# A change to a kernel

A Trainium2 kernel in raw Bass. Each change is traced through the code before it is run; then its result is given, and at the end why.

## The inputs

From the reference program:

~~~python
D_MODEL = 1024
BATCH = 1
SEQ = 1024
DEPTH = 2
DEC_BATCH = 8
DEC_SEQ = 16
PAST_LEN = 1024
CHUNK = 64
N_A = DEPTH // 2
N_B = DEPTH - N_A
HGRN_EXPAND = 128
A_WIDTH = D_MODEL
A_HEADS = A_WIDTH // HGRN_EXPAND
A_DK = HGRN_EXPAND
A_DV = A_WIDTH // A_HEADS
B_HEADS = 16
Q_LORA = 512
KV_LORA = 256
NOPE_DIM = 128
ROPE_DIM = 64
B_DV = 128
B_WIDTH = B_HEADS * B_DV
Q_BLOCK = 128
ROPE_BASE = 10000.0
EPS = 1e-6
NEG_INF = -1e30
ATTN_SCALE = (NOPE_DIM + ROPE_DIM) ** -0.5
ALPHA = (2 * DEPTH) ** 0.25
BETA = (8 * DEPTH) ** -0.25
kernel_name = 'hybrid_hgrn2_mla_yoco_stream_step'
_drawn_inputs = setup_inputs
def setup_inputs(seed: int = 0) -> dict:
    key = jax.random.key(seed)
    ks = jax.random.split(key, 20)
    nrm = lambda k, shp, s: jax.random.normal(k, shp, jnp.float32) * s
    return {
        'x_prompt': nrm(ks[0], (BATCH, SEQ, D_MODEL), 1.0),
        'x_sample': nrm(ks[1], (DEC_BATCH, DEC_SEQ, D_MODEL), 1.0),
        'state_hgrn': nrm(ks[2], (N_A, DEC_BATCH, A_HEADS, A_DK, A_DV), 0.5),
        'cache_ckv': nrm(ks[3], (DEC_BATCH, PAST_LEN, KV_LORA), 1.0),
        'cache_krope': nrm(ks[4], (DEC_BATCH, PAST_LEN, ROPE_DIM), 1.0),
        'w_in_a': nrm(ks[5], (N_A, D_MODEL, 4 * A_WIDTH), D_MODEL ** -0.5),
        'lb_gamma': nrm(ks[6], (N_A + 1, A_WIDTH), 0.1),
        'a_norm_g': 1.0 + nrm(ks[7], (N_A, A_DV), 0.02),
        'w_out_a': nrm(ks[8], (N_A, A_WIDTH, D_MODEL), BETA * A_WIDTH ** -0.5),
        'w_dkv': nrm(ks[9], (D_MODEL, KV_LORA + ROPE_DIM), D_MODEL ** -0.5),
        'kv_norm_g': 1.0 + nrm(ks[10], (KV_LORA,), 0.02),
        'w_uk': nrm(ks[11], (KV_LORA, B_HEADS, NOPE_DIM), KV_LORA ** -0.5),
        'w_uv': nrm(ks[12], (KV_LORA, B_HEADS, B_DV), KV_LORA ** -0.5),
        'w_in_b': nrm(ks[13], (N_B, D_MODEL, Q_LORA + B_WIDTH), D_MODEL ** -0.5),
        'q_norm_g': 1.0 + nrm(ks[14], (N_B, Q_LORA), 0.02),
        'w_uq': nrm(ks[15], (N_B, Q_LORA, B_HEADS * (NOPE_DIM + ROPE_DIM)), Q_LORA ** -0.5),
        'w_out_b': nrm(ks[16], (N_B, B_WIDTH, D_MODEL), BETA * B_WIDTH ** -0.5),
        'ln_g': 1.0 + nrm(ks[17], (DEPTH, D_MODEL), 0.02),
        'ln_b': nrm(ks[18], (DEPTH, D_MODEL), 0.02),
    }
def setup_inputs(seed=0):
    import zlib
    import numpy as np
    out = dict(_drawn_inputs(seed))
    spreads = {}
    factors = {'cache_ckv': 5.324,
     'cache_krope': 8.0,
     'a_norm_g': 8.0,
     'kv_norm_g': 2.73,
     'w_uk': 3.165,
     'q_norm_g': 8.0,
     'w_uq': 2.881}
    for name, (base, spread) in spreads.items():
        noise = np.random.default_rng([zlib.crc32(name.encode()), seed]).standard_normal(out[name].shape)
        drawn = base * np.exp(spread * noise) if base else spread * noise
        out[name] = jnp.asarray(drawn.astype(out[name].dtype))
    for name, factor in factors.items():
        out[name] = (out[name] * factor).astype(out[name].dtype)
    return out
~~~

## The kernel

This version passes the check below. Parts that the changes do not touch are left out, as marked.

~~~python
from contextlib import ExitStack
import numpy as np
import concourse.bass as bass
from concourse import mybir
F32 = mybir.dt.float32
F32R = mybir.dt.float32r
I32 = mybir.dt.int32
ACT = mybir.ActivationFunctionType
ALU = mybir.AluOpType
AX = mybir.AxisListType
P = 128
D = 1024
KD = D // P
SEQ, NSEQ, SLEN, PAST = 1024, 8, 16, 1024
T = SEQ + NSEQ * SLEN
NT = T // P
NPB = SEQ // P
TG = 384
# ... lines 19 to 22 left out
HEADS, QL, KVL, RD, NOPE, DV = 16, 512, 256, 64, 128, 128
# ... lines 24 to 28 left out
BANK = 512
def flat(ap):
    return ap.rearrange("p a b -> p (a b)")
# ... lines 32 to 68 left out
    def sb(self, name, shape, dt=F32):
# ... lines 70 to 72 left out
    def sem(self, name):
        self.sems.append(self.nc.alloc_semaphore(name))
        return self.sems[-1]
    def kept_sem(self, name):
        return self.nc.alloc_semaphore(name)
def round_high(nc, high, x):
    return nc.scalar.activation(high, x, ACT.Identity)
def round_low(nc, low, x, high):
    return nc.vector.tensor_tensor(low, x, high.bitcast(F32), ALU.subtract)
# ... lines 82 to 91 left out
    def take(self, name, shape, dt=F32):
        n = 4
        for s in shape:
            n *= s
        return self.nc.alloc_sbuf_tensor_at(name, [P] + list(shape), dt, offset=self.reserve(n))
    def reserve(self, n):
        n = (n + 31) // 32 * 32
        region = next(r for r in self.regions if r[0] + n <= r[1])
        region[0] += n
        return region[0] - n
FEW = 2816
STAGE = 4 * 2 * QD + 4 * 2 * P
EARLY = 6
# ... lines 105 to 132 left out
    gh, gl, _ = shared.tile_of(t)
    for h in range(2):
        cols = slice(h * BANK, (h + 1) * BANK)
        mm = product(nc, bank[:, h], (gh[:, i], gl[:, i]), (shared.w_h[i][:, cols], shared.w_l[i][:, cols]), i == 0, i == KD - 1)
# ... lines 137 to 153 left out
        first = Arena(nc, (sh.base, sh.base + 6 * KD * P * 4))
# ... lines 155 to 173 left out
        late = 2 * EARLY * P * 4
# ... lines 175 to 198 left out
        final_stored, og_stored = m.sem("a_final_stored"), m.sem("a_og_stored")
        prep = m.sem("a_prep")
        zeroed = m.sem("a_zeroed")
# ... lines 202 to 221 left out
        block = ctx.enter_context(nc.Block())
# ... lines 223 to 476 left out
            def high(h, c):
                act.wait_ge(w_loaded[c % 2], h * 32 + 16 * (c // 2 + 1))
                if not (isinstance(h, int) and h == 0 and c < 2):
                    act.wait_ge(proj_done, h * 4 + (c - 1))
                round_high(nc, w_h[c % 2][:], w_raw[c % 2][:]).then_inc(wh_ready, 1)
# ... lines 482 to 636 left out
            def low(h, c):
                dve.wait_ge(wh_ready, h * 4 + c + 1)
                round_low(nc, w_l[c % 2][:], w_raw[c % 2][:], w_h[c % 2][:]).then_inc(wl_ready, 1)
# ... lines 640 to 669 left out
                def scores(n):
                    dve.wait_ge(zeroed, 5)
                    dve.wait_ge(pe_did[f"C{n}"], h)
                    nc.vector.copy_predicated(flat(sct[:]), mask_p[:], bank(f"C{n}")).then_inc(out_of[f"C{n}"], 1)
# ... lines 674 to 700 left out
                def normed(n):
                    w = 4 if n < 2 else 1
                    dve.wait_ge(rs_step, h * 6 + (2 * n - 4))
                    nc.vector.tensor_tensor(on[:, 0:w], osb[:, 0:w], rs[:, 0:w].rearrange("p (a o) -> p a o", o=1).broadcast_to([P, w, P]), ALU.mult).then_inc(on_ready, 1)
# ... lines 705 to 823 left out
KEPT = 2 * 4 * T + 2 * 2 * SEQ + 2 * SEQ
# ... lines 825 to 827 left out
def middle_programs(nc, k, m, kept_at, heads):
# ... lines 829 to 835 left out
    def row(x, t):
        return d[x][bass.ds(t, 1)].rearrange("o t d -> (o t) d")
# ... lines 838 to 845 left out
    k.ct_h, k.ct_l = kept.take("ct_h", [2, SEQ], F32R), kept.take("ct_l", [2, SEQ], F32R)
# ... lines 847 to 866 left out
    c_raw = Arena(nc, (kvw_at - 2 * KD * P * 4, kvw_at)).take("m_c_raw", [2, KD, P])
# ... lines 868 to 876 left out
    late = Arena(nc, (stage_at + STAGE * 4, acts_at), (kept_at + 4 * KEPT, kept_at + size))
    sg = late.take("m_sg", [2, T])
    sums = late.take("m_sums", [T])
    rs_row = late.take("m_rs_row", [T])
    rt = late.take("m_rt", [2, 2, half])
    sq = late.take("m_sq", [KVL])
    cn = late.take("m_cn", [2, KVL])
    krn = late.take("m_krn", [2, 2, RD])
    kvg = late.take("m_kvg", [KVL])
    bank = k.bank
    def py(t):
        b = (4, 0, 2, 6)[t] if t < 4 else (0, 2)[t % 2]
        return bank[:, b:b + 2]
# ... lines 890 to 898 left out
    ln_loaded, const_loaded = m.kept_sem("m_ln_loaded"), m.kept_sem("m_const_loaded")
# ... lines 900 to 905 stand in the diff
     ss_done, ms9_ready, rs9_ready, rep_ready, spread, spread_out, cq_scaled, cq_high, cq_low,
     kv_done, kms_done, krs_step, c_ready, rope_step, kr_ready, turned_k, th_k, tl_k) = (
# ... lines 908 to 912 left out
    block = Programs()
    def columns_free(eng, i):
        if i < NCQ:
            eng.wait_ge(cq_out, i + 1)
        else:
            eng.wait_ge(gate_out, i - NCQ + 1)
    def gates_stored(eng):
        for s in gate_stored:
            eng.wait_ge(s, 16 * (HEADS // 2))
# ... lines 922 to 928 stand in the diff
            if i >= 2:
                sp.wait_ge(c_done, i - 1)
            sp.dma_start(c_raw[:, i % 2], w_cols[:, :, i * P:(i + 1) * P]).then_inc(c_loaded[i % 2], 16)
        def load_pair(t):
            raw, n = sh.pair_of(t)[2], 2 if t < NT - 1 else 1
            dst = raw[:].rearrange("p h a t -> p h (a t)") if n == 2 else raw[:, :, 0]
# ... lines 935 to 960 left out
        for i in range(NCOL):
# ... lines 962 to 964 left out
            if j >= 0:
# ... lines 966 to 970 left out
# ... lines 971 to 978 stand in the diff
    def _(pool):
# ... lines 980 to 1113 left out
    def _(act):
# ... lines 1115 to 1165 left out
        def spread_copy(n, tiles, b):
            act.wait_ge(spread, n + 1)
            nc.scalar.copy(rs_row[:, tiles.start * P:tiles.stop * P], bank[:, b, 0:len(tiles) * P]).then_inc(spread_out, 1)
# ... lines 1169 to 1174 stand in the diff
            column_tile(i)
        for j in range(HEADS):
# ... lines 1177 to 1185 left out
            before, now = behind_gate(j)
# ... lines 1187 to 1197 left out
    def _(dve):
# ... lines 1199 to 1304 left out
        for j in range(HEADS):
            column_tile(NCQ + j)
            if j == 0:
# ... lines 1308 to 1310 left out
                nc.vector.tensor_copy(sums[:].rearrange("p (a b) -> p a b", a=NT), rs9[:].rearrange("p (a o) -> p a o", o=1).broadcast_to([P, NT, P])).then_inc(rep_ready, 1)
            if 4 <= j < 4 + NCQ:
                low_latent(j - 4)
# ... lines 1314 to 1320 stand in the diff
            if 12 <= j < 15:
                heads.split_low(dve, 2 * (j - 12))
                heads.split_low(dve, 2 * (j - 12) + 1)
    def bank_free(pe, b):
        if b < 3:
            pe.wait_ge(gate_out, HEADS - 1)
# ... lines 1327 to 1333 stand in the diff
    block.w_loaded, block.x_loaded, block.stored = w_loaded, x_loaded, stored
    block.S = dict(wh_ready=wh_ready, wl_ready=wl_ready, first_high=first_high, first_low=first_low, gh_ready=gh_ready, gl_ready=gl_ready,
                   y_done=y_done, sum_done=sum_done, stats_done=stats_done, mv_done=mv_done, rstd_step=rstd_step,
                   x_ready=x_ready, gain_done=gain_done)
    return block
PAIRS = HEADS // 2
QB = SEQ // P
GQ = 2 * P
ORDER = [(0, 0), (0, 2), (0, 1), (0, 3), (1, 0), (1, 2), (1, 1), (1, 3)]
NG = len(ORDER)
# ... lines 1344 to 1363 left out
BESIDE = {0: ("KB0", 0), 1: ("QB0", 0), 2: ("KB1", 0), 3: ("QB1", 0), 4: ("QB2", 0), 6: ("QL", 0),
# ... lines 1365 to 1372 stand in the diff
    return FIRST_PLACE[s] if first and s in FIRST_PLACE else PLACE.get(s, 1)
PIECES = [2 * QD] * 4 + [2 * GQ] * 2
WPARTS = len(PIECES)
def heads_programs(nc, k, m, kept_at):
    d = k.d
    block = Programs()
    ends = nc.sbuf_top + 2 * KD * T * 4
    size = 2 * KD * D * 4
    block.weights_at = weights_at = kept_at + size + FEW + 4 * KD * P * 4
    block.stage_at = stage_at = weights_at + 2 * STAGE * 4
# ... lines 1383 to 1394 left out
    block.tables_at = stage_at + STAGE * 4 + 8 * T
    qs = big.take("h_qs", [2, P])
    qn_h, qn_l = big.take("h_qn_h", [2, T], F32R), big.take("h_qn_l", [2, T], F32R)
    kt_h, kt_l = big.take("h_kt_h", [2, SEQ], F32R), big.take("h_kt_l", [2, SEQ], F32R)
# ... lines 1399 to 1405 left out
    bank = k.bank
    names = ("uq_loaded ukv_loaded wh_ready wl_ready table_loaded proj_done proj_high proj_out rope_cos rope_moved rope_sin rope_sum rq_high rq_out s_done masked max_done "
             "exp_done inv_done scale_go p_ready t_done t_high t_out pv_done o_out ql_stored qr_stored qs_ready").split()
    S = {n: m.sem("h_" + n) for n in names}
# ... lines 1410 to 1414 left out
    og_stored = [m.sem(f"h_og_stored{i}") for i in range(2)]
# ... lines 1416 to 1430 left out
        return max(i for i, (uu, _, _) in enumerate(TSTEPS) if uu == u) + 1
# ... lines 1432 to 1435 left out
        at = (0, 3 * TG, PB * SEQ - 3 * TG)[tg] + i * TG
# ... lines 1437 to 1451 left out
        for dst, src in ((uk, "w_uk"), (uv, "w_uv")):
# ... lines 1453 to 1457 left out
    block.load_first, block.load_table = load_first, load_table
# ... lines 1459 to 1511 left out
    def _(pe):
# ... lines 1513 to 1560 left out
        def scores(pr, u, first=False):
# ... lines 1562 to 1579 left out
        def turn(pr, u):
            e, qb, g = place_of(u)
            pe.wait_ge(S["p_ready"], pr * UNITS + u + 1)
            for i, (uu, place, w) in enumerate(TSTEPS):
                if uu != u:
                    continue
                if i >= TB:
                    pe.wait_ge(S["t_out"], pr * len(TSTEPS) + i - TB + 1)
                else:
                    pe.wait_ge(S["proj_out"], pr * NP + STEP[("V1", "V2", "V3")[i]] + 1)
                for j in range(w):
                    key = 2 * g + 1 - (place + j)
                    mm = nc.tensor.transpose(bank[:, 4 + i % TB, j * P:j * P + P], p[:, u % PB, key * P:(key + 1) * P], k.ident[:])
                mm.then_inc(S["t_done"], 1)
        def values(pr, G, first):
            e, g = ORDER[G]
            pe.wait_ge(S["t_out"], pr * len(TSTEPS) + last_turn(G // 2 * 4 + 2 + G % 2))
            if G == 0:
                pe.wait_ge(S["proj_out"], pr * NP + STEP["V3"] + 1)
            if G == 0 and first:
                k.bank_free(pe, 7)
            else:
                pe.wait_ge(S["o_out"], pr * NG + G)
            nb = 2 * (g + 1)
            order = [*range(1, nb), 0]
            for i in order:
                b, cols = nb - 1 - i, slice(e * P, e * P + P)
                q = slice(0 if i else P, GQ)
                mm = product(nc, value_out(G)[:, q], (v_h[:, b, cols], v_l[:, b, cols]),
                             (pt_h[G % 2][:, i, q], pt_l[G % 2][:, i, q]), i == 1, i == order[-1])
            mm.then_inc(S["pv_done"], 1)
        for s in FIRST_PROJ[:7]:
            proj(0, s, True)
        def body(pr, first, last):
# ... lines 1614 to 1620 left out
            scores(pr, 2)
            for u in range(UNITS):
# ... lines 1623 to 1630 stand in the diff
                    values(pr, u // 4 * 2 - 2 + u % 2, first)
                turn(pr, u)
# ... lines 1633 to 1640 stand in the diff
        if i == 0:
# ... lines 1642 to 1648 left out
    def _(act):
# ... lines 1650 to 1821 left out
            nc.vector.tensor_tensor(x, value_out(G), x, ALU.mult).then_inc(S["o_out"], 1)
# ... lines 1823 to 1891 left out
    def bank_free(pe, b):
        if b == 1:
            pe.wait_ge(S["proj_out"], PAIRS * NP)
        elif b < 4:
            pe.wait_ge(S["exp_done"], PAIRS * UNITS - 1 + b // 2)
        elif b < 7:
            pe.wait_ge(S["t_out"], PAIRS * len(TSTEPS))
        else:
            pe.wait_ge(S["o_out"], PAIRS * NG)
    block.bank_free = bank_free
    block.S, block.og_stored = S, og_stored
    block.split_high = lambda act, i: split_high(act, 0, i)
    block.split_low = lambda dve, i: split_low(dve, 0, i)
    return block
KB = PAST // P
KS = PAST + SLEN
# ... lines 1908 to 1915 stand in the diff
    block = Programs()
    kr_at = kept_at + 4 * (KEPT - 2 * SEQ)
    tables_end = heads.tables_at + 8 * T
    ends = nc.sbuf_top + 2 * KD * T * 4
    early = Arena(nc, (kept_at, kr_at))
    late = Arena(nc, (tables_end, ends), (kr_at, heads.weights_at))
    beside = Arena(nc, (heads.tables_at - 8 * T, heads.tables_at))
    spare = Arena(nc, (heads.weights_at, heads.stage_at - 2 * GQ * 4))
    ct_h, ct_l, kt_h, kt_l = [None] * 2, [None] * 2, [None] * 2, [None] * 2
    block.first_rows_at = kept_at
# ... lines 1926 to 1932 stand in the diff
    qr_raw = Arena(nc, (heads.tables_at, tables_end)).take("s_qr_raw", [HEADS, P])
    c_raw = [k.stage[:, 0:(KB + 1) * KVL].rearrange("p (j e) -> p j e", e=KVL), c_raw1[:]]
    c_h, c_l = late.take("s_c_h", [2, KB + 1, KVL], F32R), late.take("s_c_l", [2, KB + 1, KVL], F32R)
    block.middle_at = late.regions[0][0]
# ... lines 1937 to 1942 stand in the diff
    gate = Arena(nc, (heads.tables_at, tables_end)).take("s_gate", [HEADS, P])
    mx = late.take("s_mx", [2, 1])
    rsum = late.take("s_rsum", [2, 1])
# ... lines 1946 to 1966 stand in the diff
        with eng.Fori(1, NSEQ // 2 - 1) as pair:
            body(pair * 2, 0, False, False)
# ... lines 1969 to 2005 stand in the diff
# ... lines 2006 to 2009 left out
    def store_values(sp):
        for j in range(4):
            sp.wait_ge(S["uv_out"], j + 1)
# ... lines 2013 to 2019 stand in the diff
            nc.gpsimd.memset(x.bitcast(F32), 0.0).then_inc(S["zeroed"], 1)
    block.zero_loads, block.zero_keys = zero_loads, zero_keys
    @block.gpsimd
    def _(pool):
        pool.wait_ge(heads.S["pv_done"], PAIRS * NG)
        pool.wait_ge(heads.S["o_out"], PAIRS * NG)
# ... lines 2026 to 2057 stand in the diff
            b = turn_bank(pe, n, at)
            pe.wait_ge(S["p_ready"], i * 2 + (1 if j < 2 else 2))
            if j < 4:
                for x in range(4):
                    s = (4 * (j % 2) + x) * P
                    mm = nc.tensor.transpose(b[:, x * P:x * P + P], p[:, j // 2, s:s + P], k.ident[:])
            else:
                for x in range(2):
# ... lines 2066 to 2083 stand in the diff
                if qt == 0 and c == 0 and not (isinstance(i, int) and i < 2):
                    pe.wait_ge(S["o_out"], i - 1)
                out, kc = bank[:, 3 * qt + c, 0:KC], slice(c * KC, (c + 1) * KC)
                for a in range(2):
                    product(nc, out, (q_h[:, par, a, q], q_l[:, par, a, q]), (ct_h[par][:, a, kc], ct_l[par][:, a, kc]), a == 0, False)
                nc.tensor.matmul(out, rq[:, par, q], kt_l[par][:, kc], start=False, stop=False)
                mm = nc.tensor.matmul(out, rq[:, par, q], kt_h[par][:, kc], start=False, stop=True)
# ... lines 2091 to 2102 stand in the diff
                a = n // 3
                for s in range(n % 3 * 3, n % 3 * 3 + 3):
                    mm = product(nc, bank[:, 0, a * QS:a * QS + QS], (c_h[:, par, s, a * P:a * P + P], c_l[:, par, s, a * P:a * P + P]),
# ... lines 2106 to 2149 stand in the diff
            for a in range(2):
                mm = nc.tensor.matmul(bank[:, 6 + j % 2, h % 4 * P:h % 4 * P + P], uv[:, a, h * DV:h * DV + DV], olat[:, a, h], start=a == 0, stop=a == 1)
        mm.then_inc(S["uv_done"], 1)
    block.project_values = project_values
    def step_columns(i):
        return slice(i * SLEN, i * SLEN + SLEN) if isinstance(i, int) else bass.ds(i * SLEN, SLEN)
    def q_high(act, i, par):
        if not (isinstance(i, int) and i < 2):
            act.wait_ge(S["s_done"], i * 2 - 2)
        cols = step_columns(i)
# ... lines 2160 to 2176 stand in the diff
            if not (isinstance(i, int) and i < 2):
                act.wait_ge(S["o_done"], i - 1)
        part = slice(n * (KB + 1) // NCP, (n + 1) * (KB + 1) // NCP)
        round_high(nc, c_h[:, par, part], c_raw[par][:, part]).then_inc(S["ch_ready"], 1)
    block.cache_high = cache_high
    def first_queries_high(act):
# ... lines 2183 to 2201 stand in the diff
            act.wait_ge(S["t_done"], n + 1)
# ... lines 2203 to 2206 left out
            o.then_inc(S["t_high"], 1)
# ... lines 2208 to 2216 stand in the diff
            act.wait_ge(S["inv_done"], i * 2 + qt + 1)
            nc.scalar.activation(p[:, qt], p[:, qt], ACT.Identity, scale=rsum[:, qt]).then_inc(S["p_ready"], 1)
        def result(i):
# ... lines 2220 to 2222 left out
            o.then_inc(S["o_out"], 1)
# ... lines 2224 to 2264 stand in the diff
                result(i - 1)
# ... lines 2266 to 2275 stand in the diff
        return nc.vector.scalar_tensor_tensor(out=out, in0=x, scalar=SCALE, in1=high.bitcast(F32), op0=ALU.mult, op1=ALU.subtract)
    def q_low(dve, i, par):
        dve.wait_ge(S["qh_ready"], i + 1)
        cols = step_columns(i)
        for a in range(2):
            v = lambda x: x[:, par, a].rearrange("p (h l) -> p h l", h=HEADS)
# ... lines 2282 to 2299 stand in the diff
        round_low(nc, c_l[:, par, part], c_raw[par][:, part], c_h[:, par, part]).then_inc(S["cl_ready"], 1)
    block.cache_low = cache_low
    def first_queries_low(dve):
# ... lines 2303 to 2319 stand in the diff
                to = (slice(None), slice(4 * (j % 2), 4 * (j % 2) + 4), slice(j // 2 * P, j // 2 * P + P))
                o = round_low(nc, pt_l[to], b.rearrange("p (a q) -> p a q", a=4), pt_h[to])
            else:
                o = round_low(nc, pt_l[0:SLEN, KB], b[0:SLEN, 0:2 * P], pt_h[0:SLEN, KB])
            o.then_inc(S["t_out"], 1)
# ... lines 2325 to 2331 left out
        def inverted(i, qt):
            dve.wait_ge(S["exp_done"], i * 2 + qt + 1)
            nc.vector.reciprocal(rsum[:, qt], rsum[:, qt]).then_inc(S["inv_done"], 1)
        def body(i, par, first, last):
# ... lines 2336 to 2381 stand in the diff
            dve.wait_ge(S["uv_done"], j + 1)
            g = flat(gate[:, 4 * j:4 * j + 4])
            nc.vector.tensor_tensor(g, bank[:, 6 + j % 2], g, ALU.mult).then_inc(S["uv_out"], 1)
    block.gate_values = gate_values
    block.S = S
    block.spare_at, block.late_at, block.kr_at = heads.weights_at, tables_end, kr_at
    return block
def output_programs(nc, k, m, kept_at, middle, heads, samples):
# ... lines 2390 to 2393 left out
    def row(x, t):
        return d[x][t]
    block = Programs()
    ends = nc.sbuf_top + 2 * KD * T * 4
    w_bytes, g_bytes = 8 * D, 8 * GP * first_tiles * P
    first = Arena(nc, (kept_at, samples.kr_at), (heads.stage_at, heads.stage_at + 4 * STAGE))
# ... lines 2400 to 2403 left out
        at = arena.reserve(size)
        both = nc.alloc_sbuf_tensor_at(name, [P, 2] + shape, F32R, offset=at)
        raw = nc.alloc_sbuf_tensor_at(name + "_raw", [P] + shape, F32, offset=at + size // 2)
# ... lines 2407 to 2420 left out
    bank = k.bank
# ... lines 2422 to 2491 left out
        cols = slice(h * BANK, (h + 1) * BANK)
        gh, gl, _ = g[kt // GP]
        wh, wl, _ = w[kt]
# ... lines 2495 to 2578 left out
        for par in range(2):
# ... lines 2580 to 2641 left out
                last.then_inc(gl_ready, 1)
# ... lines 2643 to 2654 stand in the diff
    k = Kept()
# ... lines 2656 to 2658 left out
    with nc.sbuf_tensor("ident", [P, P], F32) as k.ident, nc.psum_tensor("ps", [P, 8, BANK], F32) as k.bank:
        with ExitStack() as low:
            with ExitStack() as acts:
# ... lines 2662 to 2664 left out
                with ExitStack() as ctx:
# ... lines 2666 to 2697 left out
                    def _(dve):
# ... lines 2699 to 2702 left out
def kernel(**inputs):
    import concourse.bacc as bacc
    from concourse.bass_utils import run_bass_kernel_spmd
# ... lines 2706 to 2711 stand in the diff
    d.update({n: nc.dram_tensor(n, list(s), F32, kind="Internal").ap() for n, s in SCRATCH.items()})
# ... lines 2713 to 2717 left out
~~~

## The check

Each version is built for the chip and then run in the instruction-level simulator with its race detector on. The run must end, and the outputs must be finite and agree with the reference within bounds. A version can fail by a data race, a semaphore race, a deadlock, NaN or inf, wrong values, a read of memory that it has not written, or a refusal by the build. The simulator fills memory that was never written with NaN and refuses most reads of bytes that still belong to an earlier tile.

## Change 1, to the kernel above

~~~diff
--- before.py
+++ after.py
@@ -900,6 +900,7 @@
     c_loaded = [m.sem(f"m_c_loaded{i}") for i in range(2)]
     gate_stored = [m.sem(f"m_gate_stored{i}") for i in range(2)]
     kv_stored = [m.sem(f"m_kv_stored{i}") for i in range(2)]
+    own_stored = m.sem("m_own_stored")
     (first_high, first_low, wh_ready, wl_ready, gh_ready, gl_ready, y_done, sum_done, stats_done, mv_done, rstd_step,
      x_ready, turned, th_done, tl_done, const_set, gain_done,
      ch_ready, cl_ready, c_done, cq_out, sums_step, sig_done, gate_out, kv_loaded, kvh_ready, kvl_ready,
@@ -922,7 +923,7 @@
     k.gates_stored = gates_stored
     def behind_gate(j):
         t = j - 3
-        return (t - 1 if 0 <= t - 1 < NPB else None), (t if 0 <= t < NT else None)
+        return (t - 1 if 0 <= t - 1 < NT else None), (t if 0 <= t < NT else None)
     @block.sync
     def _(sp):
         def load_columns(i):
@@ -971,8 +972,12 @@
                 if j == 10:
                     heads.load_table(sp, 0)
                     heads.load_table(sp, 1)
+            if j == HEADS - 2:
+                sp.wait_ge(th_k, NT)
+                sp.dma_start(d["scratch_own"], sums[:, 0:3 * P]).then_inc(own_stored, 16)
         store_gate(HEADS - 1)
         gates_stored(sp)
+        sp.wait_ge(own_stored, 16)
         sp.wait_ge(kv_stored[0], 32 * ((NT + 1) // 2))
         sp.wait_ge(kv_stored[1], 32 * (NT // 2))
     @block.gpsimd
@@ -1169,6 +1174,9 @@
         def turned_high(t):
             b, cols = bank[:, 6 + t % 2], slice(t * P, (t + 1) * P)
             act.wait_ge(turned_k, t + 1)
+            if t == NT - 1:
+                nc.scalar.copy(sums[:, 0:3 * P], b[:, 0:3 * P]).then_inc(th_k, 1)
+                return
             round_high(nc, k.ct_h[:, :, cols], b[:, 0:2 * P].rearrange("p (a q) -> p a q", a=2))
             round_high(nc, k.kr_h[:, cols], b[:, 2 * P:3 * P]).then_inc(th_k, 1)
         for i in range(NCQ):
@@ -1314,7 +1322,7 @@
             if 3 <= j < 3 + NCQ:
                 scale_latent(j - 3)
             before, now = behind_gate(j)
-            if before is not None:
+            if before is not None and before < NPB:
                 turned_low_latent(before)
             if now is not None:
                 latent(now)
@@ -1327,7 +1335,7 @@
         elif b < 6:
             pe.wait_ge(gate_out, HEADS)
         elif b == 6:
-            pe.wait_ge(c_ready, NT)
+            pe.wait_ge(th_k, NT)
         else:
             pe.wait_ge(tl_k, NPB)
     k.bank_free = bank_free
@@ -1365,8 +1373,8 @@
           9: ("QA0", 1), 10: ("QA1", 1), 11: ("KA0", 1), 12: ("KA1", 1), 13: ("QA2", 1), 14: ("R0", 1), 15: ("R1", 1)}
 SPLITS = {5: (0, 1), 6: (2, 3), 7: (4, 5)}
 NE = 5
-KEYS_FROM = 9
-NKT = 7
+KEYS_FROM = 12
+NKT = 3
 def step_of(s, first):
     return FIRST_PROJ.index(s) if first else STEP[s]
 def place(s, first):
@@ -1623,8 +1631,6 @@
                 if u in BESIDE and not (last and BESIDE[u][1]):
                     s, n = BESIDE[u]
                     proj(pr + n, s, first and not n)
-                if last and KEYS_FROM <= u < KEYS_FROM + NKT - 1:
-                    k.samples.turn_first(pe, u - KEYS_FROM)
                 if u + 3 < UNITS:
                     scores(pr, u + 3)
                 if u >= 4 and u % 4 < 2:
@@ -1633,8 +1639,6 @@
             values(pr, NG - 2, first)
             if not last:
                 proj(pr + 1, "R2", False)
-            else:
-                k.samples.turn_first(pe, NKT - 1)
             values(pr, NG - 1, first)
         pairs(pe, body)
     def split_high(act, pr, i):
@@ -1908,8 +1912,8 @@
 KC = 352
 KPAD = 3 * KC
 QS = HEADS * SLEN
-TURNS = ["W1", "W4", "W2", "W3", "K0", "K1", "K2", "K3", "K4", "K5", "K6", "W0"]
-BEFORE = TURNS[:4]
+TURNS = ["W0", "W1", "W4", "W2", "W3"]
+BEFORE = TURNS[1:]
 NCP = 3
 def samples_programs(nc, k, m, kept_at, heads):
     d = k.d
@@ -1926,7 +1930,8 @@
     ct_h[0], ct_l[0] = early.take("s_ct_h0", [2, KPAD], F32R), early.take("s_ct_l0", [2, KPAD], F32R)
     kt_h[0], kt_l[0] = early.take("s_kt_h0", [KPAD], F32R), early.take("s_kt_l0", [KPAD], F32R)
     q_h, q_l = early.take("s_q_h", [2, 2, QS], F32R), early.take("s_q_l", [2, 2, QS], F32R)
-    kr_raw = early.take("s_kr_raw", [2, KB + 1, 2, RD])
+    own_raw = early.take("s_own_raw", [2, KS])
+    early.reserve(4 * (2 * (KB + 1) * 2 * RD - 2 * KS))
     c_raw1 = early.take("s_c_raw1", [KB + 1, KVL])
     ql_raw = spare.take("s_ql_raw", [HEADS, 2, P])
     rq = spare.take("s_rq", [2, QS], F32R)
@@ -1937,6 +1942,9 @@
     ct_h[1], ct_l[1] = late.take("s_ct_h1", [2, KPAD], F32R), late.take("s_ct_l1", [2, KPAD], F32R)
     kt_h[1], kt_l[1] = late.take("s_kt_h1", [KPAD], F32R), late.take("s_kt_l1", [KPAD], F32R)
     block.middle_end = late.regions[0][0]
+    raw_at = lambda x, name, shape: nc.alloc_sbuf_tensor_at(name, [P] + shape, F32, offset=x)
+    ct_raw = [raw_at(kept_at + 8 * KPAD, "s_ct_raw0", [2, KPAD]), raw_at(block.middle_at + 8 * KPAD, "s_ct_raw1", [2, KPAD])]
+    kt_raw = [raw_at(kept_at + 20 * KPAD, "s_kt_raw0", [KPAD]), raw_at(block.middle_at + 20 * KPAD, "s_kt_raw1", [KPAD])]
     pt_h, pt_l = late.take("s_pt_h", [KB + 1, QS], F32R), late.take("s_pt_l", [KB + 1, QS], F32R)
     p = beside.take("s_p", [2, KPAD])
     olat = late.take("s_olat", [2, HEADS, P])
@@ -1946,21 +1954,14 @@
     bank = k.bank
     uv = flat(ql_raw[:].rearrange("p h a t -> p h (a t)")).rearrange("p (a e) -> p a e", a=2)
     names = ("q_loaded uv_loaded zeroed qh_ready ql_ready s_done masked max_done exp_done inv_done p_ready t_done t_high t_out "
-             "o_done o_out ch_ready cl_ready uv_done uv_out og_stored").split()
+             "o_done o_out ch_ready cl_ready kh_ready kl_ready uv_done uv_out og_stored").split()
     S = {n: m.sem("s_" + n) for n in names}
     c_loaded = [m.sem(f"s_c_loaded{i}") for i in range(2)]
-    kr_loaded = [m.sem(f"s_kr_loaded{i}") for i in range(2)]
-    cache_loaded = m.sem("s_cache_loaded")
-    def turns(i):
-        if not isinstance(i, int):
-            return TURNS
-        return [x for x in TURNS if not (i == 0 and x in BEFORE) and not (i == NSEQ - 1 and x[0] == "K")]
-    def turn_number(i, x):
-        if isinstance(i, int):
-            n = NKT + sum(len(turns(j)) for j in range(i)) + (turns(i).index(x) if i < NSEQ else BEFORE.index(x))
-            return n, 6 + n % 2
-        at = NKT + len(turns(0)) - len(TURNS) + TURNS.index(x)
-        return i * len(TURNS) + at, 6 + at % 2
+    ct_loaded = [m.sem(f"s_ct_loaded{i}") for i in range(2)]
+    kt_loaded = [m.sem(f"s_kt_loaded{i}") for i in range(2)]
+    def turn_number(i, x, par):
+        at = TURNS.index(x)
+        return i * len(TURNS) + at, 6 + (par + at) % 2
     def seqs(eng, body):
         body(0, 0, True, False)
         body(1, 1, False, False)
@@ -1969,37 +1970,46 @@
             body(pair * 2 + 1, 1, False, False)
         body(NSEQ - 2, 0, False, False)
         body(NSEQ - 1, 1, False, True)
-    def step_of_keys(j):
-        return [("c", 0, 0, 4), ("c", 0, 4, 4), ("c", 1, 0, 4), ("c", 1, 4, 4), ("kr", 0, 0, 4), ("kr", 0, 4, 4), ("new", 0, 8, 1)][j]
     def load_cache(sp, i, par):
         row = lambda x: d[x][bass.ds(i, 1)].rearrange("o s e -> (o s) e")
         sp.dma_start(c_raw[par][:, 0:KB], row("cache_ckv").rearrange("(j p) e -> p j e", p=P)).then_inc(c_loaded[par], 16)
         sp.dma_start(c_raw[par][0:SLEN, KB], row("ckv_sample")).then_inc(c_loaded[par], 16)
-    def load_rotary(sp, i, par):
-        row = lambda x: d[x][bass.ds(i, 1)].rearrange("o s e -> (o s) e")
+    def own(i):
+        return d["scratch_own"].rearrange("p (a t) -> p a t", a=3)[:, :, step_columns(i)]
+    def latent_raw(i, par):
+        return own_raw[:] if isinstance(i, int) and i == 1 else ct_raw[par][:, :, 0:KS]
+    def load_latent_keys(sp, i, par):
+        raw = latent_raw(i, par)
+        sp.dma_start(raw[:, :, 0:PAST], d["cache_ckv_turned"][bass.ds(i, 1)].rearrange("o p a s -> (o p) a s")).then_inc(ct_loaded[par], 16)
+        sp.dma_start(raw[:, :, PAST:KS], own(i)[:, 0:2]).then_inc(ct_loaded[par], 16)
+    def load_rotary_keys(sp, i, par):
         for copy in range(2):
-            sp.dma_start(kr_raw[:, par, 0:KB, copy], row("cache_krope").rearrange("(j p) e -> p j e", p=P)).then_inc(kr_loaded[par], 16)
-            sp.dma_start(kr_raw[0:SLEN, par, KB, copy], row("krope_sample")).then_inc(kr_loaded[par], 16)
-    def load(sp, i, par):
-        load_cache(sp, i, par)
-        load_rotary(sp, i, par)
+            sp.dma_start(kt_raw[par][copy * RD:(copy + 1) * RD, 0:PAST], d["cache_krope_turned"][bass.ds(i, 1)].rearrange("o e s -> (o e) s")).then_inc(kt_loaded[par], 16)
+        sp.dma_start(kt_raw[par][:, PAST:KS], own(i)[:, 2]).then_inc(kt_loaded[par], 16)
     def load_queries(sp):
         sp.dma_start(ql_raw[:].rearrange("p (r e) a t -> p r (e a t)", e=2), d["scratch_ql"].rearrange("r p t -> p r t")).then_inc(S["q_loaded"], 16)
         sp.dma_start(qr_raw[0:RD].rearrange("p (r e) t -> p r (e t)", e=2), d["scratch_qr"].rearrange("r p t -> p r t")).then_inc(S["q_loaded"], 16)
     def load_first_cache(sp):
-        sp.wait_ge(S["zeroed"], 4)
+        sp.wait_ge(S["zeroed"], 2)
         load_cache(sp, 0, 0)
     def load_first_keys(sp):
-        load_rotary(sp, 0, 0)
+        load_latent_keys(sp, 0, 0)
+        load_rotary_keys(sp, 0, 0)
     def load_second_keys(sp):
-        load(sp, 1, 1)
+        load_cache(sp, 1, 1)
+        load_latent_keys(sp, 1, 1)
     block.load_first_cache = load_first_cache
     block.load_queries, block.load_first_keys, block.load_second_keys = load_queries, load_first_keys, load_second_keys
     @block.sync
     def _(sp):
         def body(i, par):
+            sp.wait_ge(S["s_done"], i * 2 - 2)
+            load_latent_keys(sp, i, par)
+            load_rotary_keys(sp, i, par)
             sp.wait_ge(S["cl_ready"], i * NCP - NCP)
-            load(sp, i, par)
+            load_cache(sp, i, par)
+        sp.wait_ge(heads.S["pv_done"], PAIRS * NG)
+        load_rotary_keys(sp, 1, 1)
         with sp.Fori(1, NSEQ // 2) as pair:
             body(pair * 2, 0)
             body(pair * 2 + 1, 1)
@@ -2013,7 +2023,7 @@
             sp.dma_start(d["scratch_og"][4 * j:4 * j + 4, :, SEQ:T].rearrange("h p t -> p h t"), gate[:, 4 * j:4 * j + 4]).then_inc(S["og_stored"], 16)
     block.store_values, block.load_uv = store_values, load_uv
     def zero_loads(pool):
-        for x in (c_raw[0][:, KB], c_raw[1][:, KB], flat(kr_raw[:, 0, KB:KB + 1].rearrange("p o a b -> p o (a b)")), flat(kr_raw[:, 1, KB:KB + 1].rearrange("p o a b -> p o (a b)"))):
+        for x in (c_raw[0][:, KB], c_raw[1][:, KB]):
             nc.gpsimd.memset(x, 0.0).then_inc(S["zeroed"], 1)
     def zero_keys(pool):
         for x in (ct_h[0][:, :, KS:], ct_l[0][:, :, KS:], kt_h[0][:, KS:], kt_l[0][:, KS:]):
@@ -2026,32 +2036,11 @@
         for x in (ct_h[1][:, :, KS:], ct_l[1][:, :, KS:], kt_h[1][:, KS:], kt_l[1][:, KS:], pt_h[:, KB], pt_l[:, KB]):
             nc.gpsimd.memset(x.bitcast(F32), 0.0).then_inc(S["zeroed"], 1)
     def turn_bank(pe, n, at):
-        if isinstance(n, int) and n < NKT + 2:
+        if isinstance(n, int) and n < 2:
             heads.bank_free(pe, at)
         else:
             pe.wait_ge(S["t_out"], n - 1)
         return bank[:, at]
-    def turn_keys(pe, j, b, par):
-        what, a, s0, w = step_of_keys(j)
-        if what == "new":
-            for x in range(2):
-                nc.tensor.transpose(b[:, x * P:x * P + P], c_raw[par][:, KB, x * P:x * P + P], k.ident[:])
-            mm = nc.tensor.transpose(b[:, 2 * P:3 * P], kr_raw[:, par, KB].rearrange("p a b -> p (a b)"), k.ident[:])
-        else:
-            for x in range(w):
-                src = c_raw[par][:, s0 + x, a * P:a * P + P] if what == "c" else kr_raw[:, par, s0 + x].rearrange("p a b -> p (a b)")
-                mm = nc.tensor.transpose(b[:, x * P:x * P + P], src, k.ident[:])
-        mm.then_inc(S["t_done"], 1)
-    def turn_first(pe, j):
-        if j == 0:
-            heads.bank_free(pe, 1)
-            pe.wait_ge(c_loaded[0], 32)
-        else:
-            pe.wait_ge(S["t_out"], j)
-        if j == 4:
-            pe.wait_ge(kr_loaded[0], 64)
-        turn_keys(pe, j, bank[:, 1], 0)
-    block.turn_first = turn_first
     @block.tensor
     def _(pe):
         def turn_weights(j, i, n, at):
@@ -2066,18 +2055,8 @@
                     mm = nc.tensor.transpose(b[0:SLEN, x * P:x * P + P], p[:, x, PAST:KS], k.ident[:])
             mm.then_inc(S["t_done"], 1)
         def turn(x, i, par):
-            if isinstance(i, int) and i < NSEQ and x not in turns(i):
-                return
-            n, at = turn_number(i, x)
-            if x[0] == "K":
-                if x == "K0":
-                    pe.wait_ge(c_loaded[1 - par], (i + par) * 16 + 32)
-                if x == "K4":
-                    pe.wait_ge(kr_loaded[1 - par], (i + par) * 32 + 64)
-                turn_keys(pe, int(x[1]), turn_bank(pe, n, at), 1 - par)
-            else:
-                j = int(x[1])
-                turn_weights(j, i if j == 0 else i - 1, n, at)
+            n, at = turn_number(i, x, par)
+            turn_weights(int(x[1]), i, n, at)
         def scores(i, par, qt, beside):
             q = slice(qt * P, qt * P + P)
             for n, c in enumerate((1, 2, 0) if qt == 0 else (0, 1, 2)):
@@ -2091,12 +2070,9 @@
                 if n == 2:
                     mm.then_inc(S["s_done"], 1)
                 if beside[n]:
-                    turn(beside[n], i, par)
+                    turn(beside[n], i - 1, 1 - par)
         def values(i, par, beside):
-            if isinstance(i, int):
-                pe.wait_ge(S["t_out"], turn_number(i + 1, "W3")[0] + 1)
-            else:
-                pe.wait_ge(S["t_out"], i * len(TURNS) + (turn_number(1, "W3")[0] + 1))
+            pe.wait_ge(S["t_out"], i * len(TURNS) + len(TURNS))
             pe.wait_ge(S["cl_ready"], i * NCP + NCP)
             pe.wait_ge(S["exp_done"], i * 2 + 3 if not (isinstance(i, int) and i == NSEQ - 1) else 2 * NSEQ)
             for n in range(6):
@@ -2106,44 +2082,40 @@
                                  (pt_h[:, s], pt_l[:, s]), s == 0, s == KB)
                 if n == 5:
                     mm.then_inc(S["o_done"], 1)
-                if beside:
+                if beside[n]:
                     turn(beside[n], i + 1, 1 - par)
         def body(i, par, first, last):
             pe.wait_ge(S["ql_ready"], i + 1)
+            pe.wait_ge(S["kl_ready"], i * NKT + NKT)
             if first:
                 for b in range(6):
                     heads.bank_free(pe, b)
-                pe.wait_ge(S["t_out"], NKT)
-                pe.wait_ge(S["zeroed"], 8)
-            else:
-                if isinstance(i, int) and i == 1:
-                    pe.wait_ge(S["zeroed"], 14)
-                pe.wait_ge(S["t_out"], turn_number(i, "W1")[0] - 1)
-                pe.wait_ge(S["exp_done"], i * 2 - 1)
-            if first:
-                scores(i, par, 0, ["K0", "K1", "K2"])
-                scores(i, par, 1, ["K3", "K4", "K5"])
-                for x in ("K6", "W0"):
-                    turn(x, i, par)
+                pe.wait_ge(S["zeroed"], 6)
+                for qt in range(2):
+                    scores(i, par, qt, [None] * 3)
+                turn("W0", i, par)
                 return
+            if isinstance(i, int) and i == 1:
+                pe.wait_ge(S["zeroed"], 12)
+            pe.wait_ge(S["exp_done"], i * 2 - 1)
             scores(i, par, 0, ["W1", "W4", "W2"])
             pe.wait_ge(S["exp_done"], i * 2)
-            scores(i, par, 1, ["W3", "K0", "K1"])
-            values(i - 1, 1 - par, ["K2", "K3", "K4", "K5", "K6", "W0"])
+            scores(i, par, 1, ["W3", None, None])
+            values(i - 1, 1 - par, [None] * 5 + ["W0"])
         seqs(pe, body)
-        turn("W1", NSEQ, 0)
+        turn("W1", NSEQ - 1, 1)
         k.output.first_columns(pe, 0)
         for x in ("W4", "W2", "W3"):
-            turn(x, NSEQ, 0)
+            turn(x, NSEQ - 1, 1)
         k.output.first_columns(pe, 1)
         pe.wait_ge(S["o_out"], NSEQ - 1)
-        values(NSEQ - 1, 1, None)
+        values(NSEQ - 1, 1, [None] * 6)
     def project_values(pe, j):
         if j == 0:
             pe.wait_ge(S["uv_loaded"], 32)
             pe.wait_ge(S["o_out"], NSEQ)
         if j < 2:
-            pe.wait_ge(S["t_out"], turn_number(NSEQ, BEFORE[-1])[0] + 1)
+            pe.wait_ge(S["t_out"], NSEQ * len(TURNS))
         else:
             pe.wait_ge(S["uv_out"], j - 1)
         for h in range(4 * j, 4 * j + 4):
@@ -2160,17 +2132,21 @@
         for a in range(2):
             nc.scalar.activation(q_h[:, par, a].rearrange("p (h l) -> p h l", h=HEADS), ql_raw[:, :, a, cols], ACT.Identity, scale=SCALE)
         nc.scalar.activation(rq[0:RD, par].rearrange("p (h l) -> p h l", h=HEADS), qr_raw[0:RD, :, cols], ACT.Identity, scale=SCALE).then_inc(S["qh_ready"], 1)
-    def keys_high(act, j, n, at, par):
-        b = bank[:, at]
-        act.wait_ge(S["t_done"], n + 1)
-        what, a, s0, w = step_of_keys(j)
-        if what == "new":
-            round_high(nc, ct_h[par][:, :, PAST:KS], b[:, 0:2 * P].rearrange("p (a q) -> p a q", a=2)[:, :, 0:SLEN])
-            o = round_high(nc, kt_h[par][:, PAST:KS], b[:, 2 * P:2 * P + SLEN])
-        else:
-            dst = ct_h[par][:, a, s0 * P:(s0 + w) * P] if what == "c" else kt_h[par][:, s0 * P:(s0 + w) * P]
-            o = round_high(nc, dst, b)
-        o.then_inc(S["t_high"], 1)
+    def keys_part(i, par, j):
+        if j == 2:
+            return kt_raw[par][:, 0:KS], kt_h[par][:, 0:KS], kt_l[par][:, 0:KS]
+        return latent_raw(i, par)[:, j], ct_h[par][:, j, 0:KS], ct_l[par][:, j, 0:KS]
+    def keys_high(act, i, par, j):
+        if j == 0:
+            act.wait_ge(ct_loaded[par], (i - par) * 16 + 32)
+            if not (isinstance(i, int) and i < 2):
+                act.wait_ge(S["s_done"], i * 2 - 2)
+            if isinstance(i, int) and i == 1:
+                act.wait_ge(heads.S["pv_done"], PAIRS * NG)
+        elif j == 2:
+            act.wait_ge(kt_loaded[par], (i - par) * 24 + 48)
+        raw, high, _ = keys_part(i, par, j)
+        round_high(nc, high, raw).then_inc(S["kh_ready"], 1)
     def cache_high(act, i, par, n):
         if n == 0:
             act.wait_ge(c_loaded[par], (i - par) * 16 + 32)
@@ -2183,19 +2159,13 @@
         act.wait_ge(S["q_loaded"], 32)
         q_high(act, 0, 0)
     def first_keys_high(act, j):
-        keys_high(act, j, j, 1, 0)
+        keys_high(act, 0, 0, j)
     block.first_queries_high, block.first_keys_high = first_queries_high, first_keys_high
     @block.scalar
     def _(act):
         def high(x, i, par):
-            if isinstance(i, int) and i < NSEQ and x not in turns(i):
-                return
-            n, at = turn_number(i, x)
+            n, at = turn_number(i, x, par)
             j = int(x[1])
-            if x[0] == "K":
-                if j == 0 and not (isinstance(i, int) and i == 0):
-                    act.wait_ge(S["s_done"], i * 2)
-                return keys_high(act, j, n, at, 1 - par)
             b = bank[:, at]
             if j == 0 and not (isinstance(i, int) and i == 0):
                 act.wait_ge(S["o_done"], i)
@@ -2208,9 +2178,9 @@
         def exp(i, qt):
             act.wait_ge(S["max_done"], i * 2 + qt + 1)
             if qt == 0 and not (isinstance(i, int) and i == 0):
-                act.wait_ge(S["t_done"], turn_number(i, "W4")[0] + 1)
+                act.wait_ge(S["t_done"], i * len(TURNS) + (TURNS.index("W4") + 1 - len(TURNS)))
             elif qt == 1 and not (isinstance(i, int) and i == 0):
-                act.wait_ge(S["t_done"], turn_number(i, "W3")[0] + 1)
+                act.wait_ge(S["t_done"], i * len(TURNS))
             nc.scalar.activation(p[:, qt].rearrange("p (a b) -> p a b", a=3), bank[:, 3 * qt:3 * qt + 3, 0:KC], ACT.Exp,
                                  bias=mx[:, qt], accum_out=rsum[:, qt]).then_inc(S["exp_done"], 1)
         def normed(i, qt):
@@ -2224,41 +2194,35 @@
         def body(i, par, first, last):
             if first:
                 q_high(act, i + 1, 1 - par)
-                high("K0", i, par)
-                high("K1", i, par)
-                high("K2", i, par)
+                keys_high(act, i + 1, 1 - par, 0)
+                keys_high(act, i + 1, 1 - par, 1)
                 exp(i, 0)
-                high("K3", i, par)
+                keys_high(act, i + 1, 1 - par, 2)
                 normed(i, 0)
-                high("K4", i, par)
-                high("K5", i, par)
-                high("K6", i, par)
                 exp(i, 1)
+                normed(i, 1)
                 high("W0", i, par)
-                normed(i, 1)
                 return
             cache_high(act, i, par, 0)
-            high("W1", i, par)
+            high("W1", i - 1, 1 - par)
             cache_high(act, i, par, 1)
             for x in ("W4", "W2"):
-                high(x, i, par)
+                high(x, i - 1, 1 - par)
             exp(i, 0)
-            high("W3", i, par)
+            high("W3", i - 1, 1 - par)
             normed(i, 0)
             if last:
                 k.output.group_high(act, 0)
-            for x in ("K0", "K1"):
-                high(x, i, par)
+            else:
+                keys_high(act, i + 1, 1 - par, 0)
             exp(i, 1)
-            high("K2", i, par)
+            if not last:
+                keys_high(act, i + 1, 1 - par, 1)
             normed(i, 1)
-            for x in ("K3", "K4"):
-                high(x, i, par)
             if not last:
+                keys_high(act, i + 1, 1 - par, 2)
                 q_high(act, i + 1, 1 - par)
-            high("K5", i, par)
             cache_high(act, i, par, 2)
-            high("K6", i, par)
             if last:
                 k.output.row_high(act, 0)
             else:
@@ -2266,10 +2230,10 @@
             high("W0", i, par)
         seqs(act, body)
         for x in BEFORE[:2]:
-            high(x, NSEQ, 0)
+            high(x, NSEQ - 1, 1)
         result(NSEQ - 2)
         for x in BEFORE[2:]:
-            high(x, NSEQ, 0)
+            high(x, NSEQ - 1, 1)
         k.output.first_high(act)
         result(NSEQ - 1)
     def scaled_low(out, x, high):
@@ -2282,18 +2246,10 @@
             scaled_low(v(q_l), ql_raw[:, :, a, cols], v(q_h))
         r = lambda rows: rq[rows, par].rearrange("p (h l) -> p h l", h=HEADS)
         scaled_low(r(slice(RD, P)), qr_raw[0:RD, :, cols], r(slice(0, RD))).then_inc(S["ql_ready"], 1)
-    def keys_low(dve, j, n, at, par):
-        b = bank[:, at]
-        dve.wait_ge(S["t_high"], n + 1)
-        what, a, s0, w = step_of_keys(j)
-        if what == "new":
-            round_low(nc, ct_l[par][:, :, PAST:KS], b[:, 0:2 * P].rearrange("p (a q) -> p a q", a=2)[:, :, 0:SLEN], ct_h[par][:, :, PAST:KS])
-            o = round_low(nc, kt_l[par][:, PAST:KS], b[:, 2 * P:2 * P + SLEN], kt_h[par][:, PAST:KS])
-        else:
-            cols = slice(s0 * P, (s0 + w) * P)
-            lo, hi = (ct_l[par][:, a, cols], ct_h[par][:, a, cols]) if what == "c" else (kt_l[par][:, cols], kt_h[par][:, cols])
-            o = round_low(nc, lo, b, hi)
-        o.then_inc(S["t_out"], 1)
+    def keys_low(dve, i, par, j):
+        dve.wait_ge(S["kh_ready"], i * NKT + (j + 1))
+        raw, high, low = keys_part(i, par, j)
+        round_low(nc, low, raw, high).then_inc(S["kl_ready"], 1)
     def cache_low(dve, i, par, n):
         dve.wait_ge(S["ch_ready"], i * NCP + (n + 1))
         part = slice(n * (KB + 1) // NCP, (n + 1) * (KB + 1) // NCP)
@@ -2303,17 +2259,13 @@
         dve.wait_ge(S["q_loaded"], 32)
         q_low(dve, 0, 0)
     def first_keys_low(dve, j):
-        keys_low(dve, j, j, 1, 0)
+        keys_low(dve, 0, 0, j)
     block.first_queries_low, block.first_keys_low = first_queries_low, first_keys_low
     @block.vector
     def _(dve):
         def low(x, i, par):
-            if isinstance(i, int) and i < NSEQ and x not in turns(i):
-                return
-            n, at = turn_number(i, x)
+            n, at = turn_number(i, x, par)
             j = int(x[1])
-            if x[0] == "K":
-                return keys_low(dve, j, n, at, 1 - par)
             b = bank[:, at]
             dve.wait_ge(S["t_high"], n + 1)
             if j < 4:
@@ -2336,46 +2288,41 @@
             if first:
                 q_low(dve, i + 1, 1 - par)
                 cache_low(dve, i, par, NCP - 1)
-                low("K0", i, par)
-                low("K1", i, par)
+                keys_low(dve, i + 1, 1 - par, 0)
                 largest(i, 0)
-                low("K2", i, par)
+                keys_low(dve, i + 1, 1 - par, 1)
                 inverted(i, 0)
-                low("K3", i, par)
-                low("K4", i, par)
                 largest(i, 1)
-                low("K5", i, par)
-                low("K6", i, par)
+                keys_low(dve, i + 1, 1 - par, 2)
                 inverted(i, 1)
                 low("W0", i, par)
                 return
             cache_low(dve, i, par, 0)
-            low("W1", i, par)
+            low("W1", i - 1, 1 - par)
             cache_low(dve, i, par, 1)
-            low("W4", i, par)
+            low("W4", i - 1, 1 - par)
             largest(i, 0)
-            low("W2", i, par)
+            low("W2", i - 1, 1 - par)
             inverted(i, 0)
-            for x in ("W3", "K0"):
-                low(x, i, par)
+            low("W3", i - 1, 1 - par)
+            if not last:
+                keys_low(dve, i + 1, 1 - par, 0)
             largest(i, 1)
-            low("K1", i, par)
+            if not last:
+                keys_low(dve, i + 1, 1 - par, 1)
             inverted(i, 1)
-            for x in ("K2", "K3", "K4"):
-                low(x, i, par)
             if not last:
+                keys_low(dve, i + 1, 1 - par, 2)
                 q_low(dve, i + 1, 1 - par)
-            low("K5", i, par)
             if last:
                 k.output.group_low(dve, 0)
             cache_low(dve, i, par, 2)
             if last:
                 k.output.row_low(dve, 0)
-            for x in ("K6", "W0"):
-                low(x, i, par)
+            low("W0", i, par)
         seqs(dve, body)
         for x in BEFORE:
-            low(x, NSEQ, 0)
+            low(x, NSEQ - 1, 1)
     def gate_values(dve):
         dve.wait_ge(S["uv_loaded"], 32)
         for j in range(4):
@@ -2643,12 +2590,12 @@
     block.first_high, block.first_columns = first_high_rows, first_columns
     block.group_high, block.row_high, block.group_low, block.row_low = group_high, row_high, group_low, row_low
     return block
-INPUTS = ["state_hgrn", "cache_ckv", "cache_krope", "w_in_a", "lb_gamma", "a_norm_g", "w_out_a", "w_dkv",
+INPUTS = ["state_hgrn", "cache_ckv", "w_in_a", "lb_gamma", "a_norm_g", "w_out_a", "w_dkv",
           "kv_norm_g", "w_uk", "w_uv", "w_in_b", "q_norm_g", "w_uq", "w_out_b", "ln_g", "ln_b"]
 OUTPUTS = {"y": (NT, P, D), "state_prompt": (1, 1, AH, P, P), "ckv_prompt": (1, SEQ, KVL), "krope_prompt": (1, SEQ, RD),
            "state_sample": (1, NSEQ, AH, P, P), "ckv_sample": (NSEQ, SLEN, KVL), "krope_sample": (NSEQ, SLEN, RD)}
 SCRATCH = {"scratch_o": (AH, P, T), "scratch_x": (NT, P, D), "scratch_gate": (HEADS, P, T), "scratch_og": (HEADS, P, T),
-           "scratch_ql": (PAIRS, P, 4 * P), "scratch_qr": (PAIRS, RD, 2 * P)}
+           "scratch_ql": (PAIRS, P, 4 * P), "scratch_qr": (PAIRS, RD, 2 * P), "scratch_own": (P, 3 * P)}
 def encoder(nc, d):
     class Kept:
         pass
@@ -2706,6 +2653,8 @@
     nc = bacc.Bacc("TRN2", target_bir_lowering=False, num_devices=1)
     arrays = {n: np.ascontiguousarray(inputs[n]) for n in INPUTS}
     arrays["x"] = np.concatenate([np.asarray(inputs["x_prompt"]).reshape(NPB, P, D), np.asarray(inputs["x_sample"]).reshape(1, P, D)])
+    arrays["cache_ckv_turned"] = np.ascontiguousarray(arrays["cache_ckv"].reshape(NSEQ, PAST, 2, P).transpose(0, 3, 2, 1))
+    arrays["cache_krope_turned"] = np.ascontiguousarray(np.asarray(inputs["cache_krope"]).transpose(0, 2, 1))
     arrays.update(shape_constants())
     d = {n: nc.dram_tensor("in_" + n, list(a.shape), mybir.dt.from_np(a.dtype), kind="ExternalInput").ap() for n, a in arrays.items()}
     d.update({n: nc.dram_tensor("out_" + n, list(s), F32, kind="ExternalOutput").ap() for n, s in OUTPUTS.items()})
~~~

### Trace

1. Hunks in order.
 - 900: semaphore `own_stored`.
 - 922: `behind_gate` lets `before` reach tile 8.
 - 971: sync stores `sums[:, 0:384]` to `scratch_own` at `j == HEADS - 2` and waits for it at the end.
 - 1169: ACT `turned_high(8)` copies bank 6 into `sums`.
 - 1314, 1327: DVE skips tile 8; `bank_free(6)` waits `th_k`.
 - 1365, 1623, 1633: `KEYS_FROM` 12, `NKT` 3; PE `turn_first` removed.
 - 1908-1942: five `TURNS`; `own_raw` in place of `kr_raw`; `ct_raw`/`kt_raw` over `ct_l`/`kt_l`.
 - 1946-2019: semaphores `kh_ready`, `kl_ready`, `ct_loaded`, `kt_loaded`; transposed keys loaded by DMA; fewer zeroed pads.
 - 2026-2381: PE, ACT and DVE sequence bodies without K turns.
 - 2643, 2706: inputs and the scratch tensor.

2. Space of `own_raw`. `[2, KS]` is 2·1040·4 = 8320 bytes, and the extra reserve is 4·(2304 − 2080) = 896. The sum is 9216, equal to the old `kr_raw` (2·9·2·64·4). `s_c_raw1` stays in place.

3. Aliases. With KPAD = 1056, `s_ct_h0` takes 8448 bytes, so `ct_l[0]` starts at `kept_at + 8*KPAD`. `kt_h[0]` starts at 16·KPAD and `kt_l[0]` at 20·KPAD. `ct_raw` and `kt_raw` sit on the low halves exactly. `round_low` is then elementwise in place with unchanged indices, and the pads `KS:` are not loaded. The same offsets hold from `middle_at`.

4. Key semaphores. Each load adds 32 to `ct_loaded[par]` and 48 to `kt_loaded[par]`. At i=0 the waits are 32 and 48; at i=2, `(2-0)*16+32` = 64 and `2*24+48` = 96; at i=7, par 1, 6·16+32 = 128 and 6·24+48 = 192, four loads. Can a later load fill an earlier wait? The load for i follows `s_done >= 2i-2`, so the scores of i−2, which follow its `kl_ready`, are complete. That closes both the count and the overwrite of `ct_l[par]`. `kl_ready` is 3 per sequence against `i * NKT + NKT`.

5. Turn counts. `i*5 + at` gives W0 of sequence 0 number 0 in bank 6, W1 number 1 in bank 7. Sequence 1 has W0 at 5, bank `6+(1+0)%2` = 7; number 4 (W3) used bank 6. Banks alternate, and `t_out >= n-1` frees the bank two turns back. `values(i)` waits `t_out >= 5i+5`, the end of W3. `exp(i, 0)` waits `t_done >= 5i-2`: for i=1, 3 turns (W0, W1, W4), after which p[0] is read out. `exp(i, 1)` waits 5i. These agree with the issue order.

6. Zero counts. Two loads' pads, four key pads and six late memsets give 2, 6 and 12, matching the new waits.

7. Heads-to-samples memory. The old first trip reached `heads.bank_free(7)`, hence `o_out`, before keys of sequence 1 were written; the new ACT wait is only `heads.S["pv_done"]`. PE reads are covered by it. Whether the DVE operands of `o_out` overlap `ct_h[1]` lies in left-out lines. The call sites of `load_first_keys` are also left out, so its guard cannot be checked.

8. Middle, tile 8. `behind_gate(12)` gives `before = 8`. ACT then waits `turned_k >= 9` and copies bank 6 to `sums[:, 0:384]`. `th_k` gets 8 + 1 = 9 = NT increments, so the sync wait and `bank_free(6)` can be met. The sync wait stands at j=14, after the ACT work of j=12 that it needs; no cycle appears in the printed lines.

9. Is `sums` still free at j=12? Its first use ends early: DVE fills it at j=0, `spread_copy` on ACT waits `spread` before copying the PSUM result to `rs_row`, so the PE reads precede the ACT copy. The old tenant is therefore ordered. What else holds those bytes?

10. Placement of `sums`. `late = Arena(nc, (stage_at + STAGE * 4, acts_at), ...)`. First comes `sg`, `[2, T]`, 8·T = 9216 bytes; then `sums`, 4·T = 4608 bytes; then `rs_row`, 4·T. So `sums` begins at `stage_at + STAGE*4 + 8*T` and the pair ends 8·T later.

11. Placement of the rotary tables of the heads: `block.tables_at = stage_at + STAGE * 4 + 8 * T`, with `tables_end = heads.tables_at + 8 * T`. If `stage_at` is one address in both programs, the tables cover exactly `sums` and `rs_row`. The definition in the middle is left out. The printed structure supports equality: the middle already has the heads' weights loaded and split (`heads.split_low` at j=12), and its arena begins just past one `STAGE*4`. The table loads held back to `j == 10`, after `sums` and `rs_row` have had their last use, fit the same reading.

12. Does the first-fit arena put them there? `sg`, `sums` and `rs_row` need 18432 bytes, and `tables_end` must lie at or below `acts_at` for the table load to be safe while gate columns still read the activations. Region 0 then holds all three.

13. Order at those bytes. Sync at j=10 runs `heads.load_table(sp, 0)` and `heads.load_table(sp, 1)`: DMA writes into `tables_at`, signalled on the heads' `table_loaded`. ACT at j=12 runs `nc.scalar.copy(sums[:, 0:3 * P], ...)` after only `turned_k`, in the printed lines. No wait on `table_loaded` stands before the copy. The Trainium skill's DMA page says data is known to have landed only when the full semaphore increment has arrived; the issue two gates earlier gives no order. So, in the printed lines, nothing orders two writes to the same 1536 bytes per partition.

14. Could it be harmless? No: if the table lands first, 384 of its columns hold latent keys when the heads rotate queries; if it lands second, `scratch_own` may carry table entries. The `own_stored` wait on sync guards neither.

15. Remaining places. `scratch_own` is written and `own_stored` awaited on sync before the later loads on the same program, so the DRAM read order closes. `cache_krope` still comes from `inputs` on the host and the transposed shapes match `o p a s` and `o e s`.

16. Weighing. The sequence loop's counts close throughout. The fault foreseen is the reuse of `sums` after the rotary table load has claimed its bytes: an ACT write against an in-flight DMA write with nothing between, which the race detector should meet in the middle program. Wrong rotary values would follow behind it. The guards left out in step 7 rank below. The remaining doubt is the unseen definition of the middle's `stage_at`.

Verdict before the run: it fails with a data race (chance of passing: 19 in 100).

### Result

The version read memory that it had not written, or went out of bounds.

~~~text
RuntimeError: Attempt to read data for sbuf tensor h_cos_3419 (id: 97) accessed memory that's potentially conflicting with
  - m_sums_3467 (line 96, 
~~~

## Trying a fix

Steps 11 to 13 found it: `h_cos`, the tensor read, is the rotary table loaded at `j == 10`, and `m_sums` overlaps it through ACT's tile-8 copy. Ids 3419 and 97 belong to `h_cos`, 3467 and line 96 to `m_sums`; the message is cut there. The table loads must follow `own_stored`; fresh space in `late` is uncertain.

~~~diff
--- before.py
+++ after.py
@@ -970,7 +970,4 @@
                 if j == 8:
                     heads.load_first(sp)
-                if j == 10:
-                    heads.load_table(sp, 0)
-                    heads.load_table(sp, 1)
             if j == HEADS - 2:
                 sp.wait_ge(th_k, NT)
@@ -979,4 +976,6 @@
         gates_stored(sp)
         sp.wait_ge(own_stored, 16)
+        heads.load_table(sp, 0)
+        heads.load_table(sp, 1)
         sp.wait_ge(kv_stored[0], 32 * ((NT + 1) // 2))
         sp.wait_ge(kv_stored[1], 32 * (NT // 2))
~~~

ACT's copy precedes `th_k`, the store follows it, and both table loads now follow the store's full count, so the table is the last writer of its bytes. The order of the two table loads and the counts stay the same, and no space is added. A consumer of the tables inside the middle program could deadlock, but none is printed. The guards on the first keys and on `ct_h[1]` rest on left-out lines and may hide a second fault. Chance of passing: 69 in 100.

The patched version passed the check.

The run confirms that the order holds in the simulator; the patched version was not run on a chip. The patch cures the fault and keeps the whole change. It gives up the overlap of the table loads with the last gates, and waiting behind `gates_stored(sp)` is more order than needed. "The table loads must follow `own_stored`" holds only while `sums` is the store's source: bytes outside the tables would also do.

## Why change 1 failed

The rule is the check's: most reads of bytes that belong to another tile are refused. Once the table is loaded, nothing may write `sums` until the heads have used their table. ACT's copy at j=12 waited for `turned_k` and wrote last. The earlier kernel had no such late write: its tile 8 made no copy into `sums`, which protected these lines.

A chip would be harmed: the code lets the copy overwrite cosines that the heads still use.

The trace in hindsight. The cause was reached in steps 10 to 14; the class was wrong. Step 16 expected "an ACT write against an in-flight DMA write with nothing between, which the race detector should meet". It assumed that the overlap would be met as a pair of unordered writes. The stated check also "refuses most reads of bytes that still belong to an earlier tile", and the printed order, table load at j=10 and copy at j=12, leaves `sums` the likely last writer before the heads read their table. Step 14 had that very order, table landing first, but took it only as wrong values.

Step 15 closed too much: it said `own_stored` is awaited before the later key loads, though the place that calls `load_first_keys` is not printed. The patched version keeps that wait where it was and passes, so no run shows that its place fails.

The open question of step 7, the ACT wait on `pv_done` alone, is untouched in the patched version. The other counts recount correctly.

To carry over. When a change gives an existing buffer a later use, compare its address range with the next program's arenas and find where the new owner is first loaded. If the late write follows that load, expect the new owner's read to be refused as well as a possible race.
